# A change to a kernel

A Trainium2 kernel in raw Bass. Each change is traced through the code before it is run; then its result is given, and at the end why.

## The inputs

From the reference program:

~~~python
D_MODEL = 1024
BATCH = 1
SEQ = 256
DEPTH = 1
MLA_HEADS = 8
QK_NOPE_DIM = 64
QK_ROPE_DIM = 32
QK_HEAD_DIM = QK_NOPE_DIM + QK_ROPE_DIM
V_HEAD_DIM = 64
Q_LORA_RANK = 256
KV_LORA_RANK = 128
ROPE_THETA = 10000.0
Q_BLOCK = 128
MLA_OUT = MLA_HEADS * V_HEAD_DIM
MLA_IN = Q_LORA_RANK + KV_LORA_RANK + QK_ROPE_DIM
RWKV_HEADS = 8
RWKV_HEAD_DIM = 64
RWKV_DIM = RWKV_HEADS * RWKV_HEAD_DIM
DECAY_LORA = 64
ICLR_LORA = 64
VRES_LORA = 32
GATE_LORA = 128
RWKV_GN_EPS = 64e-5
RWKV_IN = 3 * RWKV_DIM + DECAY_LORA + ICLR_LORA + GATE_LORA
N_IN = MLA_IN + RWKV_IN
MIX_DIM = MLA_OUT + RWKV_DIM
N_EXPERTS = 32
TOP_K = 4
D_FF_EXPERT = D_MODEL
SWIGLU_LIMIT = 7.0
SWIGLU_ALPHA = 1.702
EXPERT_BLOCK = 128
DEEPNORM_ALPHA = (2 * DEPTH) ** 0.25
DEEPNORM_BETA = (8 * DEPTH) ** -0.25
LN_EPS = 1e-5
RMS_EPS = 1e-6
DEPTH_2 = 2
D_MIX = D_MODEL
HEAD_DIM = 64
FOX_WIDTH = D_MIX // 4
DIL_WIDTH = D_MIX // 4
HGRN_WIDTH = D_MIX // 2
FOX_HEADS = FOX_WIDTH // HEAD_DIM
HGRN_EXPAND = 128
def setup_inputs(seed=0):
    out = dict(first_inputs(seed))
    for name, value in second_inputs(seed + 1).items():
        if name != "x":
            out[name + "_2"] = value
    return out
def setup_inputs(seed=0):
    import zlib
    import numpy as np
    out = dict(_drawn_inputs(seed))
    spreads = {}
    factors = {'q_norm_g': 3.226,
     'kv_norm_g': 3.079,
     'mla_out_g': 2.913,
     'rwkv_w2': 4.918,
     'rwkv_a2': 3.145,
     'rwkv_k_k': 5.948,
     'rwkv_k_a': 5.257,
     'rwkv_gn_g': 4.098,
     'rwkv_gn_b': 4.517,
     'router_b': 3.451,
     'exp_b1': 7.83,
     'exp_b2': 5.177,
     'ffn1_norm_2': 4.718,
     'mix_norm_2': 4.033,
     'hgrn_lower_bounds_2': 32.443,
     'hgrn_out_norm_2': 24.764,
     'ffn2_norm_2': 5.658,
     'final_norm_2': 8.212}
    for name, (base, spread) in spreads.items():
        noise = np.random.default_rng([zlib.crc32(name.encode()), seed]).standard_normal(out[name].shape)
        drawn = base * np.exp(spread * noise) if base else spread * noise
        out[name] = jnp.asarray(drawn.astype(out[name].dtype))
    for name, factor in factors.items():
        out[name] = (out[name] * factor).astype(out[name].dtype)
    return out
~~~

## The kernel

This version passes the check below. Parts that the changes do not touch are left out, as marked.

~~~python
from contextlib import ExitStack
import numpy as np
import concourse.bass as bass
from concourse import mybir
ALU = mybir.AluOpType
ACT = mybir.ActivationFunctionType
F32 = mybir.dt.float32
F32R = mybir.dt.float32r
I32 = mybir.dt.int32
U8 = mybir.dt.uint8
AX_X = mybir.AxisListType.X
P = 128
# ... lines 13 to 18 left out
NOPE, ROPE, VDIM = 64, 32, 64
# ... lines 20 to 22 left out
HP = RW // P
RWT = 14
CH = 64
# ... lines 26 to 51 left out
SCRATCH = 8
# ... lines 53 to 67 left out
def shape_constants():
# ... lines 69 to 95 left out
    inv = (np.float32(10000.0) ** (-np.arange(0, ROPE, 2, dtype=f) / f(ROPE))).astype(f)
# ... lines 97 to 100 left out
    inv = (np.float32(500000.0) ** (-np.arange(0, 16, 2, dtype=f) / f(16))).astype(f)
# ... lines 102 to 108 left out
    row, col = i[:, None] % CH, np.arange(CH)[None]
# ... lines 110 to 112 left out
    earlier = [(row // (2 * b) == col // (2 * b)) & (row % (2 * b) < b) & (col % (2 * b) >= b) for b in (1, 2, 4, 8, 16, 32)]
    row, col = i[:, None] % 64, np.arange(64)[None]
# ... lines 115 to 119 left out
    at, where = 0, {}
# ... lines 121 to 136 left out
    at, out = base, {}
# ... lines 138 to 147 left out
        self.engine, self.sem, self.own, self.count = engine, sem, own, {}
    def tell(self, ins, name):
        self.count[name] = self.count.get(name, 0) + 1
        ins.then_inc(self.sem(name), 1)
    def step(self, ins, name=None):
# ... lines 153 to 155 left out
class Stage:
# ... lines 157 to 162 left out
        self.block = self.nc.Block()
        self.block.__enter__()
        return self
    def sem(self, name):
        at = self.names.setdefault(name, len(self.names))
        assert self.half is None or at < self.HALF
        return self.pool[at + self.HALF * (self.half or 0)]
    def clear_former(self, gps):
        first = self.pool[0].num + self.HALF * self.former.half
        gps.sem_clear(range(first, first + len(self.former.names)))
# ... lines 173 to 179 left out
def build(nc, A, out, stop=None):
    with ExitStack() as ctx:
# ... lines 182 to 201 left out
        psum = ctx.enter_context(nc.psum_tensor("bank", [P, 8, 512], F32))
        bank = [psum[:, i, :] for i in range(8)]
# ... lines 204 to 290 left out
        with ExitStack() as c1, Stage(nc, pool, 0) as S:
            x_in = ps[:, 0:2 * D // T, :].rearrange("p (a c) t -> p a (c t)", a=TT)
            rows = sb("param_rows", [P, 2, P], where=c1)
# ... lines 294 to 316 left out
            def tile_high(act, n):
# ... lines 318 to 325 left out
                nc.scalar.activation(w_parts[0][:, n % 3, :, :], tile_weights(n), ACT.Copy).then_inc(sem("high_ready"), 1)
            def tile_low(dve, n):
                dve.wait_ge(sem("high_ready"), n + 1)
                nc.vector.tensor_tensor(w_parts[1][:, n % 3, :, :], tile_weights(n), w_parts[0][:, n % 3, :, :].bitcast(F32),
                                        ALU.subtract).then_inc(sem("low_ready"), 1)
            @S.block.sync
            def _(sp):
                sp.dma_start(rows[:, :, :], A["param_rows"].rearrange("(a p) d -> p a d", p=P)).then_inc(sem("rows_loaded"), 16)
                sp.dma_start(base[:, 0:FIRST], A["const_base"][:, 0:FIRST]).then_inc(sem("base_loaded"), 16)
                for a in range(TT):
                    sp.dma_start(x_in[:, a, :], A["x"][0][P * a:P * a + P, :]).then_inc(sem(f"x_loaded{a}"), 16)
                for n in range(ADA_THIRD):
                    load_ada(sp, 0, n)
                for n in range(IN_UNITS):
                    at = 0 if n == 0 else 416 + 256 * (n - 1)
                    load_unit(sp, "in", n, cols8(A["w_in"][0], at), DC)
                    if n == 0:
                        sp.dma_start(base[:, FIRST:BASE_N], A["const_base"][:, FIRST:BASE_N]).then_inc(sem("tables_loaded"), 16)
                        sp.dma_start(posi[turn_rows, :], A["positions"].to_broadcast([P - NOPE, T])).then_inc(sem("tables_loaded"), 16)
                    if n == 2:
                        for c in range(2):
                            sp.dma_start(w_uq[:, c, :, 0:QK], A["w_uq"][0][P * c:P * c + P, :].rearrange("p (h n) -> p h n", n=QK)).then_inc(small, 16)
                        sp.dma_start(w_uk[:, :], A["w_uk"][0]).then_inc(small, 16)
                        sp.dma_start(w_uv[:, :], A["w_uv"][0]).then_inc(small, 16)
                for n in range(ADA_THIRD):
                    load_ada(sp, 1, n)
            @S.block.scalar
            def _(act):
# ... lines 354 to 372 left out
                for n in range(N_TILES):
# ... lines 374 to 398 left out
                    elif n == 11:
                        act.wait_ge(sem("k_rotated"), 1)
                        act.wait_ge(sem("low_ready"), 6)
# ... lines 402 to 484 left out
            def _(pe):
                pe.wait_ge(sem("base_loaded"), 16)
                pe.wait_ge(sem("rows_loaded"), 16)
                nc.tensor.transpose(bank[1][:, 0:N_B], rows[0:N_B, 1, :], ident[0:N_B, 0:N_B]).then_inc(sem("params_turned"), 1)
                nc.tensor.transpose(bank[0][:, 0:N_A], rows[0:N_A, 0, :], ident[0:N_A, 0:N_A]).then_inc(sem("params_turned"), 1)
# ... lines 490 to 522 left out
                for n in range(2):
                    pe.wait_ge(sem("low_ready"), n + 1)
# ... lines 525 to 527 left out
                for n in range(2, N_TILES):
                    pe.wait_ge(sem("low_ready"), n + 1)
# ... lines 530 to 543 left out
        def attention(n, scale):
# ... lines 545 to 618 left out
            def scalar(act, st, S, after_two, after_exps):
# ... lines 620 to 632 left out
                for h in range(n):
# ... lines 634 to 636 left out
                    st.tell(nc.scalar.activation(S.turned[:, h % 2, :], bank[2 + h % 2][:, 0:3 * P], ACT.Copy), "turned_taken")
# ... lines 638 to 649 left out
        with ExitStack() as c3, Stage(nc, pool, 1, S) as S:
            @S.block.gpsimd
            def _(gps):
                S.clear_former(gps)
# ... lines 654 to 660 left out
            def heads_of(i):
                return slice(2 * i, 2 * i + 2)
# ... lines 663 to 665 left out
            def _(sp):
                sp.dma_start(lora[0:64, :], A["rwkv_w2"][0]).then_inc(recurrence_in, 16)
                sp.dma_start(lora[64:128, :], A["rwkv_a2"][0]).then_inc(recurrence_in, 16)
                sp.dma_start(g2[:, :], A["rwkv_g2"][0]).then_inc(recurrence_in, 16)
                for n in range(ADA_THIRD):
                    load_ada(sp, 2, n)
# ... lines 672 to 716 left out
            def _(act):
                st = Steps(act, sem, "act_step")
                def take(i):
                    act.wait_ge(sem("q_ready"), i + 1)
                    st.tell(nc.scalar.activation(q_all[:, heads_of(i), :], pairs_of(bank[6 + i % 2][:, :]), ACT.Copy), "q_taken")
                    act.wait_ge(sem("k_ready"), i + 1)
                    st.tell(nc.scalar.activation(k_all[0:NOPE, heads_of(i), :], pairs_of(bank[4 + i % 2][0:NOPE, :]), ACT.Copy), "k_taken")
                def take_others():
                    for i in range(2, PAIRS):
                        take(i)
                    for m in range(HP):
                        ins = nc.scalar.activation(kk_squares[:, T * m:T * m + T], ps[:, 4 + m, :], ACT.Square, scale=par("rwkv_k_k", m))
                    st.tell(ins, "kk_squares")
                nc.scalar.activation(ps[0:64, 12, :], ps[0:64, 12, :], ACT.Tanh)
                nc.scalar.activation(ps[:, 13, :], ps[:, 13, :], ACT.Sigmoid)
                for i in range(2):
                    take(i)
                def key_root():
                    act.wait_ge(sem("kk_sums"), 1)
                    st.tell(nc.scalar.activation(key_norm, bank[7][:, 0:T], ACT.Sqrt), "key_root")
                att_act(act, st, S, take_others, key_root)
                nc.scalar.activation(kk_squares[:, 0:1], ones[:, 0:1], ACT.Sigmoid)
            @S.block.vector
            def _(dve):
                st = Steps(dve, sem, "dve_step")
                def rotate(i):
                    dve.wait_ge(sem("q_taken"), i + 1)
                    own, partner, turned = (b[r, heads_of(i), :] for b, r in ((q_all, own_rows), (q_all, partner_rows), (tmp, own_rows)))
                    nc.vector.tensor_tensor(turned, partner, tab[partner_rows, 3:4, :].to_broadcast([ROPE, 2, T]), ALU.mult)
                    st.step(nc.vector.tensor_tensor(own, own, tab[own_rows, 2:3, :].to_broadcast([ROPE, 2, T]), ALU.mult))
                    st.tell(nc.vector.tensor_tensor(own, own, turned, ALU.add), "rotated")
                def after_softening(h):
                    if h < PAIRS:
                        rotate(h)
                    if h == 1:
                        for a in range(TT):
                            dve.wait_ge(sem("v_ready"), a + 1)
                            st.tell(nc.vector.tensor_copy(v_nat[:, a, :], bank[2 + a][:, :]), "v_taken")
                nc.vector.tensor_copy(spread.rearrange("p (n j) -> p n j", j=64), ident[:, 0:P:16].unsqueeze(2).to_broadcast([P, HEADS, 64]))
                def key_inverse():
                    dve.wait_ge(sem("key_root"), 1)
                    st.step(nc.vector.tensor_scalar(key_norm, key_norm, 1e-12, None, ALU.max))
                    nc.vector.reciprocal(key_norm, key_norm)
                    dve.wait_ge(used, UNIT[("ada1", ADA_THIRD - 1)] + 1)
                    nc.vector.tensor_copy(mod_rows[:, :], bank[6][:, :])
                rotate(0)
                att_dve(dve, st, S, const("causal3"), lambda pair: hT[:, pair, :], after_softening, key_inverse)
# ... lines 764 to 768 left out
        alpha_rho = sb("alpha_rho", [P, HP, 2, T], where=rwkv)
# ... lines 770 to 776 left out
        block_masks = sb("block_masks", [P, 12, CH], U8, where=rwkv)
# ... lines 778 to 780 left out
        ring_scratch = [ring[:, SCRATCH + j // 2, 1024 * (j % 2):1024 * (j % 2) + 1024] for j in range(8)]
# ... lines 782 to 784 left out
        def flat(ap):
            return ap.rearrange("p a t -> p (a t)")
        with ExitStack() as c4, Stage(nc, pool, 0, S) as S:
            @S.block.gpsimd
            def _(gps):
                S.clear_former(gps)
            sem = S.sem
            sig, csum, iclr, e2 = ring_scratch[0:4]
            key_norm, spread, kk = ring_scratch[6][:, 0:T], ring_scratch[6][:, T:T + RW], ring_scratch[7]
            decays = ring[:, SCRATCH + 2, 0:NCH * HP * (CH + 1)].rearrange("p (h c t) -> p h c t", h=HP, c=NCH)
            factor, rk = flat(beta[:, :, :]), hT[:, 4:8, :]
# ... lines 796 to 798 left out
            no_start = alpha_rho[:, 0:2, :, :].rearrange("p h x t -> p (h x t)")
            @S.block.sync
            def _(sp):
                sp.dma_start(rc[:, :], A["const_rwkv"]).then_inc(consts_loaded, 16)
                sp.dma_start(block_masks[:, :, :], A["const_blocks"]).then_inc(blocks_loaded, 16)
                sp.dma_start(wo_first[:, :, :], wo_rows(0)).then_inc(wo_first_loaded, 16)
            @S.block.tensor
            def _(pe):
# ... lines 807 to 833 left out
                for j in range(2):
                    ins = nc.tensor.matmul(bank[6 + j][:, :], heads64, flat(rk[:, 2 * j:2 * j + 2, :]), start=True, stop=True)
                ins.then_inc(sem("bonus_ready"), 1)
                for which, src in enumerate((lambda m: alpha_rho[:, m, 0, :], lambda m: beta[:, m, :], lambda m: kappa[:, m, :])):
# ... lines 838 to 844 left out
            def _(act):
# ... lines 846 to 863 left out
                st.tell(nc.scalar.activation(decays[:, :, :, 1:CH + 1], in_chunks(three(csum)), ACT.Exp, scale=-EXP_M05), "exps")
                st.tell(nc.scalar.activation(e2, csum, ACT.Exp, scale=EXP_M05), "exps")
                act.wait_ge(sem("gate_ready"), 1)
                for j in range(2):
                    nc.scalar.activation(flat(gate[:, 2 * j:2 * j + 2, :]), bank[4 + j][:, :], ACT.Copy)
                for n in range(8):
                    which = (3, 0, 1, 2)[n // 2]
                    act.wait_ge(sem("nat_ready"), n + 1)
                    st.tell(nc.scalar.activation(nat[:, which, n % 2, :], bank[n % 4][:, :], ACT.Copy), "nat_taken")
            @S.block.vector
            def _(dve):
# ... lines 875 to 878 left out
                st.step(nc.vector.memset(no_start[:, 0:HP * T:CH], 0.0))
# ... lines 880 to 888 left out
                st.step(nc.vector.tensor_tensor(flat(k), flat(k), factor, ALU.mult))
                dve.wait_ge(sem("mod_turned"), 1)
                dst, bias = mod_third(1)
                st.step(nc.vector.tensor_tensor(dst, turned_columns(bank[6][:, :]), bias, ALU.add))
                nc.vector.tensor_scalar(mod[:, 16:24], mod[:, 16:24], 1.0, None, ALU.add)
                for m in range(HP):
                    ins = nc.vector.scalar_tensor_tensor(rk[:, m, :], r[:, m, :], par("rwkv_r_k", m), k[:, m, :], ALU.mult, ALU.mult)
                st.tell(ins, "rk_ready")
                dve.wait_ge(sem("exps"), 1)
                st.tell(nc.vector.scalar_tensor_tensor(in_chunks(alpha_rho[:, :, 0, :]), in_chunks(three(kk)), -1.0, decays[:, :, :, 0:CH],
                                                       ALU.mult, ALU.mult), "factors")
                st.step(nc.vector.tensor_tensor(kk, kk, iclr, ALU.mult))
                dve.wait_ge(sem("exps"), 2)
                st.tell(nc.vector.tensor_tensor(flat(beta[:, :, :]), kk, e2, ALU.mult), "factors")
                st.tell(nc.vector.tensor_tensor(flat(k), flat(k), e2, ALU.mult), "factors")
                nc.vector.tensor_tensor(in_chunks(alpha_rho[:, :, 1, :]), in_chunks(r), decays[:, :, :, 1:CH + 1], ALU.mult)
                nc.vector.tensor_copy(chunk_decay[:, :, :], decays[:, :, :, CH])
                dve.wait_ge(sem("bonus_ready"), 1)
                for j in range(2):
                    nc.vector.tensor_tensor(bonus[:, 2 * j:2 * j + 2, :].rearrange("p a t -> p (a t)"), bank[6 + j][:, :], flat(v[:, 2 * j:2 * j + 2, :]), ALU.mult)
        if stop == "rwkv_prep":
# ... lines 910 to 922 stand in the diff
            ta_t = sb("ta_t", [P, HP, T], where=c5)
# ... lines 924 to 929 stand in the diff
            def system(h2, hp, a):
                return 8 * h2 + 2 * hp + a
            def head_cols(h2, hp):
                return slice(P * hp + 64 * h2, P * hp + 64 * h2 + 64)
            def tokens(a, ph):
                return slice(P * a + CH * ph, P * a + CH * ph + CH)
            def half_rows(ph):
                return slice(64 * ph, 64 * ph + 64)
            def inverse_rows(s_, ph):
                return half_rows(ph if s_ % 2 else 1 - ph)
            def group(x, g):
                return x[:, g:NS:2, :]
# ... lines 942 to 947 stand in the diff
                load_unit(sp, "wo", 0, wo_rows(1), 2)
                for n in range(0, 8, 2):
                    k = (n + 4) % 8
                    sp.wait_ge(used, UNIT[("ada2", n + 1)] + 1)
                    sp.dma_start(ring[:, k:k + 2, :], up_rows(0, k)).then_inc(loaded[k], 16)
            @S.block.tensor
            def _(pe):
                def products(src, hq, bank_of):
                    for hp in (2 * hq, 2 * hq + 1):
                        for a in range(TT):
                            at = 2 * P * (hp % 2) + P * a
                            for h2 in range(2):
                                for ph in range(2):
                                    ins = nc.tensor.matmul(bank[bank_of(h2)][half_rows(ph), at:at + P], src[half_rows(h2), hp, tokens(a, ph)],
                                                           alpha_rho[half_rows(h2), hp, :, tokens(a, ph)], start=True, stop=True)
# ... lines 963 to 971 stand in the diff
                def wait_x(n, g):
                    if n:
# ... lines 974 to 980 stand in the diff
                        pe.wait_ge(sem(f"grown{g}"), n)
                    else:
                        pe.wait_ge(sem("inv_set"), 2)
                def growth(n, g):
                    if n == LEVELS - 1:
                        return
                    if n == 0:
                        pe.wait_ge(sem("products_taken"), 2)
                    for s_ in range(g, NS, 2):
                        for ph in range(2):
# ... lines 991 to 1009 stand in the diff
                        for ph in range(2):
                            r = half_rows(ph)
                            ins = nc.tensor.matmul(bank[6 + q][r, 64 * (s_ % 8):64 * (s_ % 8) + 64], a2[r, s_, :], nat[r, 3, a, head_cols(h2, hp)],
                                                   start=True, stop=True)
# ... lines 1014 to 1021 stand in the diff
                    wait_growth_t(n, 0)
# ... lines 1023 to 1030 stand in the diff
                    if n in KAPPA_LEVELS:
                        pe.wait_ge(sem("products_taken"), 4 + 2 * n)
                        products(kappa, n, lambda h2: 6 + h2)
                    if n == LEVELS - 1:
                        pe.wait_ge(sem("products_taken"), 8)
                        values(0)
                    wait_growth_t(n, 1)
                    if n + 1 < LEVELS:
                        wait_x(n + 1, 0)
                    for s_ in range(0, NS, 2):
# ... lines 1041 to 1048 stand in the diff
                    growth(n, 1)
                values(1)
                for g in range(2):
                    pe.wait_ge(sem(f"grown_t{g}"), LEVELS)
                for q in range(2):
                    pe.wait_ge(sem("a2v_taken"), q + 1)
                    for h2, hp, a in SYSTEMS[8 * q:8 * q + 8]:
                        s_ = system(h2, hp, a)
                        at = P * (s_ % 4)
                        for ph in range(2):
                            r = half_rows(ph)
                            ins = nc.tensor.matmul(bank[s_ // 4][r, at:at + P], inv_t[r, s_, :], nat[r, 0:5:4, a, head_cols(h2, hp)], start=True, stop=True)
                        if s_ % 4 == 3:
                            ins.then_inc(sem("za_ready"), 1)
                for hp in range(HP):
                    for a in range(TT):
                        at = CH * (2 * hp + a)
                        for h2 in range(2):
                            for ph in range(2):
                                ins = nc.tensor.matmul(bank[4 + ph][half_rows(h2), at:at + CH], nat[half_rows(ph), 0, a, head_cols(h2, hp)],
                                                       inv_t[half_rows(ph), system(h2, hp, a), :], start=True, stop=True)
                ins.then_inc(sem("ta_ready"), 1)
                pe.wait_ge(sem("za_taken"), 4)
                for hp in range(HP):
                    for a in range(TT):
                        at = 64 * (HP * a + hp)
                        for h2 in range(2):
                            for ph in range(2):
                                r = half_rows(ph)
                                nc.tensor.matmul(bank[6 + ph][half_rows(h2), at:at + 64], za[r, system(h2, hp, a), 0:64],
                                                 nat[r, 1, a, head_cols(h2, hp)], start=True, stop=False)
                        for h2 in range(2):
                            for ph in range(2):
                                r = half_rows(ph)
                                ins = nc.tensor.matmul(bank[6 + ph][half_rows(h2), at:at + 64], ident[r, r], ident[r, r], start=False, stop=True)
                ins.then_inc(sem("m_ready"), 1)
                for hp in range(HP):
                    for a in range(TT):
                        at = 64 * (HP * a + hp)
                        for h2 in range(2):
                            for ph in range(2):
                                r = half_rows(ph)
                                nc.tensor.matmul(bank[ph][half_rows(h2), at:at + 64], nat[r, 1, a, head_cols(h2, hp)],
                                                 za[r, system(h2, hp, a), 64:P], start=(hp == 0 and a == 0), stop=False, skip_group_check=True)
                        for h2 in range(2):
                            for ph in range(2):
                                r = half_rows(ph)
                                ins = nc.tensor.matmul(bank[ph][half_rows(h2), at:at + 64], nat[r, 2, a, head_cols(h2, hp)],
# ... lines 1097 to 1112 left out
                for c in range(NCH):
                    a, ph = c // 2, c % 2
                    for hp in range(HP):
                        ins = nc.tensor.matmul(bank[4 + a][half_rows(ph), P * hp:P * hp + P], ta_t[:, hp, CH * c:CH * c + CH],
                                               states[:, c, hp, :], start=True, stop=True)
                    if ph:
                        ins.then_inc(sem("u_ready"), 1)
                for ph in range(2):
                    for hp in range(HP):
                        for a in range(TT):
                            c = 2 * a + ph
                            at = CH * (2 * hp + a)
                            nc.tensor.matmul(bank[6 + ph][:, at:at + CH], states[:, c, hp, :], alpha_rho[:, hp, 1, CH * c:CH * c + CH],
# ... lines 1126 to 1132 left out
                for hp in range(HP):
                    for a in range(TT):
                        at = CH * (2 * hp + a)
                        for h2 in range(2):
                            for ph in range(2):
                                r = half_rows(ph)
                                nc.tensor.matmul(bank[6 + ph][half_rows(h2), at:at + CH], us[r, a, hp, h2, :], a3[r, system(h2, hp, a), :],
                                                 start=False, stop=False, skip_group_check=True)
                        for h2 in range(2):
                            for ph in range(2):
                                r = half_rows(ph)
                                ins = nc.tensor.matmul(bank[6 + ph][half_rows(h2), at:at + CH], nat[r, 3, a, head_cols(h2, hp)],
                                                       a4[r, system(h2, hp, a), :], start=False, stop=True, skip_group_check=True)
                ins.then_inc(sem("o_ready"), 1)
            @S.block.scalar
            def _(act):
                st = Steps(act, sem, "act_step")
                def clear(k):
                    h2, c = k % 2, 1 + k // 2 % 3
                    rows, other = half_rows(h2), half_rows(1 - h2)
                    nc.scalar.activation((step_m, states)[k // 6][rows, c, :, other], ident[rows, None, 0:64].to_broadcast([64, HP, 64]), ACT.Copy, scale=0.0)
                act.wait_ge(consts_loaded, 16)
# ... lines 1155 to 1172 stand in the diff
                act.wait_ge(sem("ta_ready"), 1)
                for ph in range(2):
                    st.tell(nc.scalar.activation(chunks(ta_t[:, :, :], ph), bank[4 + ph][:, :].rearrange("p (s t) -> p s t", t=CH), ACT.Copy), "ta_taken")
                act.wait_ge(sem("cleared"), 1)
                act.wait_ge(sem("m_ready"), 1)
                for ph in range(2):
                    for h2 in range(2):
                        rows = half_rows(h2)
                        for a in range(TT):
                            ins = nc.scalar.activation(step_m[rows, 2 * a + ph, :, rows],
                                                       bank[6 + ph][rows, T * a:T * a + T].rearrange("p (h j) -> p h j", h=HP), ACT.Copy)
                        st.tell(ins, "m_taken")
                act.wait_ge(sem("out_sum"), 1)
                st.tell(nc.scalar.activation(out_root, bank[3][:, 0:T], ACT.Sqrt, bias=1e-6, scale=1.0 / 512), "out_root")
                for c in range(1, NCH):
                    act.wait_ge(sem("state_ready"), c)
                    for h2 in range(2):
                        rows = half_rows(h2)
                        st.tell(nc.scalar.activation(states[rows, c, :, rows], state[rows, c % 2, :, :], ACT.Copy), "states_ready")
                act.wait_ge(used, UNIT[("ada2", ADA_THIRD - 1)] + 1)
                st.tell(nc.scalar.activation(mod_rows[:, :], bank[2][:, :], ACT.Copy), "mod_rows_ready")
                act.wait_ge(sem("o_ready"), 1)
                nc.scalar.activation(chunks(hT[:, 4:8, :], 0), bank[6][:, :].rearrange("p (s t) -> p s t", t=CH), ACT.Copy)
            @S.block.vector
            def _(dve):
                st = Steps(dve, sem, "dve_step")
                above2 = rconst("above2").unsqueeze(1).to_broadcast([P, 4, P])
                def mask(dst, k, hq, b):
                    dve.wait_ge(sem("products"), k)
                    for h2 in range(2):
                        s_ = system(h2, 2 * hq, 0)
                        st.tell(nc.vector.tensor_tensor(dst[:, s_:s_ + 4, :, :].rearrange("p s x t -> p s (x t)"),
                                                        bank[b + h2][:, :].rearrange("p (s x) -> p s x", s=4), above2, ALU.mult), "products_taken")
                def block_mask(n, systems):
                    return block_masks[:, n:n + 1, :].to_broadcast([P, systems, CH])
                dve.wait_ge(blocks_loaded, 16)
                dve.wait_ge(sem("identities"), 1)
                for hq in range(2):
                    dve.wait_ge(sem("products"), hq + 1)
                    for h2 in range(2):
                        s_ = system(h2, 2 * hq, 0)
                        st.tell(nc.vector.copy_predicated(inv_t[:, s_:s_ + 4, :], block_mask(6, 4),
                                                          bank[6 * hq + h2][:, :].rearrange("p (s x t) -> p s x t", s=4, x=2)[:, :, 0, :]), "inv_t_set")
                dve.wait_ge(sem("low_turned"), 1)
                dve.wait_ge(sem("identities"), 2)
                for h2 in range(2):
                    st.tell(nc.vector.copy_predicated(inv[:, 8 * h2:8 * h2 + 8, :], block_mask(0, 8),
                                                      bank[2 + h2][:, :].rearrange("p (s t) -> p s t", t=CH)), "inv_set")
                dve.wait_ge(consts_loaded, 16)
                for hq in range(2):
                    for h2 in range(2):
                        s_ = system(h2, 2 * hq, 0)
                        st.tell(nc.vector.tensor_tensor(a3[:, s_:s_ + 4, :], bank[6 * hq + h2][:, :].rearrange("p (s x t) -> p s x t", s=4, x=2)[:, :, 1, :],
                                                        rconst("above2")[:, CH:2 * CH].unsqueeze(1).to_broadcast([P, 4, CH]), ALU.mult), "products_taken")
                dve.wait_ge(sem("inv_t_set"), 4)
                dve.wait_ge(sem("inv_set"), 2)
                for n in range(LEVELS):
                    for g in range(2):
                        dve.wait_ge(sem(f"growth_t{g}"), n + 1)
                        if n:
                            dve.wait_ge(sem(f"grown_t{g}"), n)
                        st.tell(nc.vector.copy_predicated(group(inv_t, g), block_mask(6 + n + 1, 8), bank[2 + g][:, :].rearrange("p (s t) -> p s t", t=CH)),
                                f"grown_t{g}")
                        if n + 1 < LEVELS:
                            dve.wait_ge(sem(f"growth{g}"), n + 1)
                            if n:
                                dve.wait_ge(sem(f"grown{g}"), n)
                            st.tell(nc.vector.copy_predicated(group(inv, g), block_mask(n + 1, 8), bank[g][:, :].rearrange("p (s t) -> p s t", t=CH)),
                                    f"grown{g}")
                    if n in KAPPA_LEVELS:
                        mask(a2_a4, 3 + n, n, 6)
                for k in range(4):
                    dve.wait_ge(sem("za_ready"), k + 1)
                    st.tell(nc.vector.tensor_copy(flat(za[:, 4 * k:4 * k + 4, :]), bank[k][:, :]), "za_taken")
# ... lines 1247 to 1277 left out
                nc.vector.tensor_copy(chunks(hT[:, 4:8, :], 1), bank[7][:, :].rearrange("p (s t) -> p s t", t=CH))
        if stop == "rwkv0":
            return
        with ExitStack() as c6, Stage(nc, pool, 0, S) as S:
            @S.block.gpsimd
            def _(gps):
                S.clear_former(gps)
# ... lines 1285 to 1287 left out
            pairs = [flat(o[:, 2 * j:2 * j + 2, :]) for j in range(2)]
            square_pairs = [flat(sq[:, 2 * j:2 * j + 2, :]) for j in range(2)]
            @S.block.sync
            def _(sp):
                for n in (1, 2):
                    load_unit(sp, "wo", n, wo_rows(n + 1), 2)
# ... lines 1294 to 1319 left out
            def _(act):
                for j in range(2):
                    act.wait_ge(sem("centered"), j + 1)
                    nc.scalar.activation(square_pairs[j], pairs[j], ACT.Square).then_inc(sem("squares"), 1)
                for j in range(2):
                    act.wait_ge(sem("vars"), j + 1)
                    nc.scalar.activation(square_pairs[j], bank[6 + j][:, :], ACT.Sqrt, bias=64e-5, scale=1.0 / 64).then_inc(sem("roots"), 1)
            @S.block.vector
            def _(dve):
                st = Steps(dve, sem, "dve_step")
                for j in range(2):
                    dve.wait_ge(sem("means"), j + 1)
                    st.tell(nc.vector.scalar_tensor_tensor(pairs[j], bank[4 + j][:, :], -1.0 / 64, pairs[j], ALU.mult, ALU.add), "centered")
                for j in range(2):
                    dve.wait_ge(sem("squares"), j + 1)
                    st.step(nc.vector.tensor_tensor(pairs[j], pairs[j], flat(gate[:, 2 * j:2 * j + 2, :]), ALU.mult))
                for j in range(2):
                    dve.wait_ge(sem("roots"), j + 1)
                    st.step(nc.vector.reciprocal(square_pairs[j], square_pairs[j]))
                    st.step(nc.vector.tensor_tensor(pairs[j], pairs[j], square_pairs[j], ALU.mult))
                    nc.vector.tensor_tensor(pairs[j], pairs[j], flat(bonus[:, 2 * j:2 * j + 2, :]), ALU.add)
# ... lines 1341 to 1344 left out
        def layer_norm(S, x, root, sq, banks, total=None):
# ... lines 1346 to 1408 left out
        def take_half_x(n, b, xt):
            return nc.scalar.activation(xt[:, 4 * n:4 * n + 4, :].rearrange("p c s -> p (c s)"), b[:, :], ACT.Copy)
        with ExitStack() as c7, Stage(nc, pool, 1, S) as S:
            @S.block.gpsimd
            def _(gps):
                S.clear_former(gps)
# ... lines 1415 to 1438 left out
            def _(sp):
                sp.wait_ge(sem("b_loaded"), 128)
                for k in range(0, 8, 2):
                    sp.dma_start(ring_odd[:, k:k + 2, :], up_rows(1, k)).then_inc(loaded_odd[k], 16)
                for n in (2, 3, 0, 1):
                    if 8 + n in WO_SLOTS:
                        sp.wait_ge(used, UNIT[("wo", WO_SLOTS.index(8 + n))] + 1)
                    sp.dma_start(slot3(8 + n, 2), A["exp_w2"][0, 0, T * n:T * n + T, :].rearrange("(p x) n -> p x n", x=2)
                                 ).then_inc(loaded[8 + n], 16)
# ... lines 1448 to 1498 left out
            def _(act):
# ... lines 1500 to 1506 left out
                for j in range(2):
                    nc.scalar.activation(xT[:, 4 * j:4 * j + 4, :], xT[:, 4 * j:4 * j + 4, :], ACT.Copy, scale=ALPHA).then_inc(sem("x_scaled"), 1)
                nc.scalar.activation(before_r[:, :], const("before"), ACT.Copy)
                nc.scalar.activation(ones_r[:, :], ones, ACT.Copy).then_inc(sem("rank_parts"), 1)
                act.wait_ge(sem("b_loaded"), 128)
                nc.scalar.activation(b_parts[:, :], b[:, :], ACT.Copy).then_inc(sem("b_rounded"), 1)
# ... lines 1513 to 1519 left out
                nc.scalar.activation(groups[:, :], bank[4][:, 0:T], ACT.Copy).then_inc(sem("groups_taken"), 1)
                for n in range(4):
                    act.wait_ge(sem("h_turned"), n + 1)
                    nc.scalar.activation(h_nat[:, n // 2, 512 * (n % 2):512 * (n % 2) + 512], bank[n % 2][:, :], ACT.Copy).then_inc(sem("h_turned_taken"), 1)
# ... lines 1524 to 1604 left out
        with ExitStack() as c8:
# ... lines 1606 to 1611 left out
            with nc.Fori(0, n_passes) as p, Stage(nc, pool) as S:
# ... lines 1613 to 1646 left out
                def _(pe):
# ... lines 1648 to 1704 left out
                    def down(e, side, first=2):
# ... lines 1706 to 1713 left out
                        for k in range(4):
                            w = slot3(down_slot(e, k), 2)
                            for x in range(2):
                                r = 2 * k + x
                                for dh in range(2):
                                    at, rows = 64 * (dh ^ side), 64 * (r // 4 ^ side)
# ... lines 1720 to 1796 left out
                def _(act):
# ... lines 1798 to 1804 left out
                    def take_units(e):
                        act.wait_ge(sem("u_turned"), e + 1)
                        nc.scalar.activation(ut[:, :, :].rearrange("p c s -> p (c s)"), bank[6][:, :], ACT.Copy).then_inc(sem("ut_ready"), 1)
# ... lines 1808 to 1972 left out
        def split_high(act, u):
# ... lines 1974 to 1976 left out
            nc.scalar.activation(w_bufs[0][u % BUFS], ring2[:, u % RING2, :], ACT.Copy).then_inc(high2, 1)
# ... lines 1978 to 2235 left out
        def ffn(S, f, L, base_unit, norm_name, flip, update, first_split, tables=None, opens=None, closes=None,
# ... lines 2237 to 2256 left out
            def add_low_sums(dve, m):
                if m < 3:
                    dve.wait_ge(sem(f + "low_ready"), m + 1)
# ... lines 2260 to 2274 left out
            def _(pe):
# ... lines 2276 to 2280 left out
                def multiply(n):
# ... lines 2282 to 2298 left out
                    elif mat == "down":
# ... lines 2300 to 2304 left out
                        for j, tiles in enumerate(groups):
# ... lines 2306 to 2315 left out
                            if len(groups) > 1 and j < 3:
                                ins.then_inc(sem(f + "low_ready"), 1)
# ... lines 2318 to 2351 left out
            def _(act):
                def lin_of(mat, g):
                    return silu[:, g % 2, :] if mat == "gate" else lin2[:, g % 2, :]
                def take_half(mat, g):
# ... lines 2356 to 2358 left out
                    nc.scalar.activation(pair(lin_of(mat, g)), halves_of(mat, g, 1), ACT.Copy).then_inc(sem(f + mat + "_half"), 1)
# ... lines 2360 to 2362 left out
                def unit_high(g):
                    act.wait_ge(sem(f + "u_made"), g + 1)
                    nc.scalar.activation(units[:, 2 * g:2 * g + 2, 0, :], pair(silu[:, g % 2, :]), ACT.Copy).then_inc(sem(f + "u_high"), 1)
# ... lines 2366 to 2460 left out
        def mixing(S, f, L, base_unit, flip, update):
# ... lines 2462 to 2475 left out
            def _(gps):
                for j in range(2):
                    gps.wait_ge(sem(f + "squares"), j + 3)
                    nc.gpsimd.tensor_tensor(squares[:, 2 * j:2 * j + 2, :], squares[:, 2 * j:2 * j + 2, :], squares[:, 2 * j + 4:2 * j + 6, :], ALU.add
                                            ).then_inc(sem(f + "squares_added"), 1)
                gps.wait_ge(sem(f + "squares_added"), 2)
                nc.gpsimd.tensor_tensor(squares[:, 0:2, :], squares[:, 0:2, :], squares[:, 2:4, :], ALU.add).then_inc(sem(f + "squares_added"), 1)
                gps.wait_ge(sem(f + "total"), 1)
                nc.gpsimd.memset(near, 0.0).then_inc(sem(f + "cleared"), 1)
                gps.wait_ge(sem(f + "cleared"), 1)
                nc.gpsimd.memset(at_[64:P, :, 0:3:2, 0:64], 0.0).then_inc(sem(f + "spread"), 1)
                gps.wait_ge(sem(f + "masked_in"), NEAR)
                for s in range(2):
                    gps.wait_ge(sem(f + "spread"), s + 1)
                    rows = slice(64 * s, 64 * s + 64)
                    nc.gpsimd.tensor_copy(at_[rows, :, 0:3:2, rows], near[rows, :].rearrange("p (h a t) -> p h a t", h=4, a=2)
                                          ).then_inc(sem(f + "spread"), 1)
            @S.block.tensor
            def _(pe):
# ... lines 2495 to 2531 left out
                def scores(p):
# ... lines 2533 to 2542 left out
                    for a in range(TT):
                        for x in range(2):
                            rows = slice(64 * x, 64 * x + 64)
# ... lines 2546 to 2548 left out
                        if p < 2:
                            for x in range(2):
                                rows = slice(64 * x, 64 * x + 64)
# ... lines 2552 to 2618 left out
                def hgrn_sums(j):
                    pe.wait_ge(sem(f + "o_taken"), j + 1)
                    nc.tensor.matmul(bk[7 - j][:, :], ones, flat(o_sq[:, 2 * j:2 * j + 2, :]), start=True, stop=True).then_inc(sem(f + "o_sums"), 1)
# ... lines 2622 to 2693 left out
            def _(act):
                st = Steps(act, sem, f + "act_step")
                def take(n):
# ... lines 2697 to 2706 left out
                    elif name == "hf":
                        act.wait_ge(sem(f + "dve_took"), on_dve.index(n) + 1)
                        nc.scalar.activation(flat(kr[:, two, :]), flat(fgt[:, two, :]), ACT.Sigmoid, scale=-1.0)
                        nc.scalar.activation(flat(fgt[:, two, :]), flat(fgt[:, two, :]), ACT.Sigmoid).then_inc(sem(f + "f_acted"), 1)
                    elif name == "hq":
                        act.wait_ge(sem(f + "dve_took"), on_dve.index(n) + 1)
                        nc.scalar.activation(flat(qp[:, two, :]), flat(qp[:, two, :]), ACT.Silu).then_inc(sem(f + "q_acted"), 1)
                    elif name == "hg":
                        act.wait_ge(sem(f + "dve_took"), on_dve.index(n) + 1)
                        nc.scalar.activation(flat(hg[:, two, :]), flat(hg[:, two, :]), ACT.Sigmoid).then_inc(sem(f + "g_acted"), 1)
# ... lines 2717 to 2733 left out
                def take_hgrn(j):
                    act.wait_ge(sem(f + "o_ready"), j + 1)
                    nc.scalar.activation(flat(o_sq[:, 2 * j:2 * j + 2, :]), bk[7 - j][:, :], ACT.Square)
                    nc.scalar.activation(flat(o_hgrn[:, 2 * j:2 * j + 2, :]), bk[7 - j][:, :], ACT.Copy).then_inc(sem(f + "o_taken"), 1)
                def hgrn_roots(j):
                    act.wait_ge(sem(f + "o_sums"), j + 1)
                    nc.scalar.activation(flat(o_sq[:, 2 * j:2 * j + 2, :]), bk[7 - j][:, :], ACT.Sqrt, bias=1e-6, scale=1.0 / P).then_inc(sem(f + "o_roots"), 1)
# ... lines 2741 to 3009 left out
        def end_layer(S, f, L, update, span, closes=None):
# ... lines 3011 to 3018 left out
                def _(sp):
                    if L == 0:
                        for u in range(RING2):
                            load2(sp, u)
                        sp.dma_start(posi2[:, :], A["positions_2"].to_broadcast([P, T])).then_inc(small, 16)
                        sp.dma_start(levels, A["const_levels"]).then_inc(small, 16)
                        sp.wait_ge(S.sem("bias_cleared"), 1)
                        for row in sorted(FOX_HIGH + FOX_LOW):
                            sp.dma_start(fox_bias[row:row + 4, :], A["fox_forget_bias_2"].rearrange("l h -> h l"), allow_slow_non_contiguous=True
                                         ).then_inc(small, 16)
                    sp.dma_start(w_ff[:, :, :], A["w_in_2"][L, :, 768:772].rearrange("(c p) n -> p c n", p=P)).then_inc(S.sem("m_ff_loaded"), 16)
                    for u in range(at - LAYER_UNITS + LOADS_SPLIT if L else RING2, at + LOADS_SPLIT if L < LAYERS - 1 else U_ALL):
                        load2(sp, u)
                    if closes:
                        closes[4](sp)
# ... lines 3034 to 3043 left out
def param_rows(inputs):
    rows = np.zeros((2 * P, P), np.float32)
# ... lines 3046 to 3068 left out
~~~

## The check

Each version is built for the chip and then run in the instruction-level simulator with its race detector on. The run must end, and the outputs must be finite and agree with the reference within bounds. A version can fail by a data race, a semaphore race, a deadlock, NaN or inf, wrong values, a read of memory that it has not written, or a refusal by the build. The simulator fills memory that was never written with NaN and refuses most reads of bytes that still belong to an earlier tile.

## Change 1, to the kernel above

~~~diff
--- before.py
+++ after.py
@@ -910,13 +910,10 @@
             return
         NS = HP * 2 * TT
         with ExitStack() as c5, Stage(nc, pool, 1, S) as S:
-            @S.block.gpsimd
-            def _(gps):
-                S.clear_former(gps)
             sem = S.sem
             lt_a3, a2_a4 = (ring[:, SCRATCH + j, :].rearrange("p (s x t) -> p s x t", s=NS, x=2) for j in range(2))
             a3, a2, a4 = lt_a3[:, :, 1, :], a2_a4[:, :, 0, :], a2_a4[:, :, 1, :]
-            low, inv, inv_t, xs = (x.rearrange("p (s t) -> p s t", t=CH) for x in ring_scratch[4:8])
+            inv, inv_t, xs = (x.rearrange("p (s t) -> p s t", t=CH) for x in ring_scratch[5:8])
             za = ring[:, SCRATCH + 2, :].rearrange("p (s x) -> p s x", s=NS)
             a2v = nat[:, 4, :, :].rearrange("p a (h x i) -> p x h a i", h=HP, x=2)
             us = w_kv_flat[:, 0:2 * RW].rearrange("p (a x y i) -> p a x y i", a=TT, x=HP, y=2)
@@ -924,6 +921,7 @@
             step_m = sb("step_m", [P, NCH, HP, P], where=c5)
             state = sb("state", [P, 2, HP, 64], where=c5)
             states = sb("states", [P, NCH, HP, P], where=c5)
+            low_blocks = states[:, :, :, :].rearrange("p c h t -> p (c h) t")
             LEVELS = 5
             KAPPA_LEVELS = (0, 1)
             out_squares, out_root = ps[:, 0:4, :], ps[:, 12, :]
@@ -942,6 +940,12 @@
             def chunks(ap, ph):
                 return ap.rearrange("p h (a x t) -> p (h a) x t", a=TT, x=2)[:, :, ph, :]
             SYSTEMS = [(h2, hp, a) for h2 in range(2) for hp in range(HP) for a in range(TT)]
+            @S.block.gpsimd
+            def _(gps):
+                S.clear_former(gps)
+                for a in range(2):
+                    for ph in range(2):
+                        nc.gpsimd.memset(low_blocks[half_rows(ph), a:NS:2, half_rows(ph if a == 0 else 1 - ph)], 0.0).then_inc(S.sem("low_cleared"), 1)
             @S.block.sync
             def _(sp):
                 sp.wait_ge(sem("n_ready"), 1)
@@ -963,9 +967,8 @@
                     ins.then_inc(sem("products"), 1)
                 def place(b, rows, s_):
                     return bank[b][rows, CH * (s_ // 2):CH * (s_ // 2) + CH]
-                def x_product(s_, ph):
-                    return nc.tensor.matmul(place(4 + s_ % 2, inverse_rows(s_, ph), s_), low[half_rows(ph), s_, :], inv_t[half_rows(ph), s_, :],
-                                            start=True, stop=True)
+                def x_product(s_):
+                    return nc.tensor.matmul(place(4 + s_ % 2, slice(0, P), s_), low_blocks[:, s_, :], inv_t[:, s_, :], start=True, stop=True)
                 def growth_t(s_, ph):
                     r = inverse_rows(s_, ph)
                     return nc.tensor.matmul(place(2 + s_ % 2, half_rows(ph), s_), inv[r, s_, :], xs[r, s_, :], start=True, stop=True)
@@ -974,7 +977,8 @@
                         pe.wait_ge(sem(f"grown_t{g}"), n)
                     else:
                         pe.wait_ge(sem("inv_t_set"), 4)
-                        pe.wait_ge(sem("low_ready"), 2)
+                        pe.wait_ge(sem("low_cleared"), 4)
+                        pe.wait_ge(sem("low_ready"), 2 * g + 2)
                 def wait_growth_t(n, g):
                     pe.wait_ge(sem(f"x_taken{g}"), n + 1)
                     if n:
@@ -991,19 +995,19 @@
                             r = inverse_rows(s_, ph)
                             ins = nc.tensor.matmul(place(g, r, s_), xs[r, s_, :], inv[r, s_, :], start=True, stop=True)
                     ins.then_inc(sem(f"growth{g}"), 1)
-                def lower_product(b, rows):
+                def lower_product(place, rows):
                     for hp in range(HP):
                         for a in range(TT):
-                            at = CH * (2 * hp + a)
                             for h2 in range(2):
+                                b, at = place(h2, hp, a)
                                 for ph in range(2):
-                                    ins = nc.tensor.matmul(bank[b + h2][rows(system(h2, hp, a), ph), at:at + CH], alpha_rho[half_rows(h2), hp, 0, tokens(a, ph)],
+                                    ins = nc.tensor.matmul(bank[b][rows(system(h2, hp, a), ph), at:at + CH], alpha_rho[half_rows(h2), hp, 0, tokens(a, ph)],
                                                            beta[half_rows(h2), hp, tokens(a, ph)], start=True, stop=True)
                     return ins
                 products(beta, 0, lambda h2: h2)
-                lower_product(4, lambda s_, ph: half_rows(ph)).then_inc(sem("low_product"), 1)
+                lower_product(lambda h2, hp, a: (4 + a, CH * (HP * h2 + hp)), lambda s_, ph: half_rows(ph)).then_inc(sem("low_product"), 1)
                 products(beta, 1, lambda h2: 6 + h2)
-                lower_product(2, inverse_rows).then_inc(sem("low_turned"), 1)
+                lower_product(lambda h2, hp, a: (2 + h2, CH * (2 * hp + a)), inverse_rows).then_inc(sem("low_turned"), 1)
                 def values(q):
                     for h2, hp, a in SYSTEMS[8 * q:8 * q + 8]:
                         s_ = system(h2, hp, a)
@@ -1014,8 +1018,7 @@
                     ins.then_inc(sem("a2v_ready"), 1)
                 wait_x(0, 0)
                 for s_ in range(0, NS, 2):
-                    for ph in range(2):
-                        ins = x_product(s_, ph)
+                    ins = x_product(s_)
                 ins.then_inc(sem("x_ready0"), 1)
                 for n in range(LEVELS):
                     wait_x(n, 1)
@@ -1023,8 +1026,7 @@
                     for s_ in range(0, NS, 2):
                         for ph in range(2):
                             grown = growth_t(s_, ph)
-                        for ph in range(2):
-                            ins = x_product(s_ + 1, ph)
+                        ins = x_product(s_ + 1)
                     grown.then_inc(sem("growth_t0"), 1)
                     ins.then_inc(sem("x_ready1"), 1)
                     growth(n, 0)
@@ -1041,8 +1043,7 @@
                         for ph in range(2):
                             grown = growth_t(s_ + 1, ph)
                         if n + 1 < LEVELS:
-                            for ph in range(2):
-                                ins = x_product(s_, ph)
+                            ins = x_product(s_)
                     grown.then_inc(sem("growth_t1"), 1)
                     if n + 1 < LEVELS:
                         ins.then_inc(sem("x_ready0"), 1)
@@ -1155,18 +1156,20 @@
                 for x in (inv_t, inv):
                     st.tell(nc.scalar.activation(x, rconst("same").unsqueeze(1).to_broadcast([P, NS, CH]), ACT.Copy), "identities")
                 act.wait_ge(sem("low_product"), 1)
-                for h2 in range(2):
-                    st.tell(nc.scalar.activation(flat(low[:, 8 * h2:8 * h2 + 8, :]), bank[4 + h2][:, :], ACT.Copy), "low_ready")
+                for a in range(2):
+                    for ph in range(2):
+                        st.tell(nc.scalar.activation(low_blocks[half_rows(ph), a:NS:2, half_rows(1 - ph if a == 0 else ph)],
+                                                     bank[4 + a][half_rows(ph), :].rearrange("p (s t) -> p s t", t=CH), ACT.Copy), "low_ready")
                 for n in range(LEVELS):
                     for g in range(2):
                         act.wait_ge(sem(f"x_ready{g}"), n + 1)
                         st.tell(nc.scalar.activation(group(xs, g), bank[4 + g][:, :].rearrange("p (s t) -> p s t", t=CH), ACT.Copy), f"x_taken{g}")
-                        if n:
+                        if 1 <= n <= 3:
                             clear(2 * (n - 1) + g)
                 for q in range(2):
                     act.wait_ge(sem("a2v_ready"), q + 1)
                     st.tell(nc.scalar.activation(a2v[:, q, :, :, :], bank[6 + q][:, :].rearrange("p (h a i) -> p h a i", h=HP, a=TT), ACT.Copy), "a2v_taken")
-                for k in range(2 * (LEVELS - 1), 12):
+                for k in range(6, 12):
                     clear(k)
                 nc.scalar.activation(states[:, 0, :, :], ident[:, None, :].to_broadcast([P, HP, P]), ACT.Copy, scale=0.0).then_inc(sem("cleared"), 1)
                 st.tell(nc.scalar.activation(out_squares, hT[:, 0:4, :], ACT.Square), "out_squares")
~~~

### Trace

**Step 1. The hunks in order.**
- Hunk 1: the gpsimd block moves down. `low` goes away, and `inv, inv_t, xs` now unpack `ring_scratch[5:8]`.
- Hunk 2: `low_blocks` is a view of `states` as [128, NCH*HP, 128].
- Hunk 3: the gpsimd block returns with four memsets of `low_blocks`, each incrementing `low_cleared`.
- Hunk 4: `x_product(s_)` becomes one 128-row matmul into bank 4 + s_%2.
- Hunk 5: `wait_x` at n = 0 waits on `low_cleared` 4 and on `low_ready` 2*g + 2.
- Hunk 6: `lower_product` takes a `place` function. The first call targets bank 4 + a, the second bank 2 + h2.
- Hunks 7 to 9: two `x_product` calls per system become one.
- Hunk 10: ACT makes four copies into `low_blocks`. `clear` runs in the loop for n = 1..3 only, and k = 6..11 come after the `a2v` copies.

**Step 2. Slots and shapes.** T = 256 and CH = 64 give NCH = 4. HP = 4 and TT = 2 give NS = 16. `states` has 4*4 = 16 blocks of 128 columns, so `low_blocks[:, s_, :]` exists for s_ = 0..15. The old unpacking of [4:8] gave inv = 5, inv_t = 6 and xs = 7. The new one gives the same, and slot 4 is simply no longer unpacked. No allocation grows.

**Step 3. Is the block matrix the same product?** Before, rows `half_rows(ph)` of `low` gave output rows `inverse_rows(s_, ph)`: half 1-ph for even s_, half ph for odd s_. Now output rows follow the columns of the stationary operand. ACT writes columns `half_rows(1 - ph if a == 0 else ph)` for systems a, a+2, ..., which are the same halves. For s_ = 0, ph = 0, rows 0-63 go to columns 64-127. The memset for a = 0, ph = 0 covers rows 0-63, columns 0-63. For s_ = 15, ph = 1, ACT writes rows 64-127, columns 64-127, and the memset writes rows 64-127, columns 0-63. The eight rectangles tile every block once, so nothing unwritten is read. The full rows of `inv_t` are finite, being set by the `identities` copy and `copy_predicated` before `inv_t_set` reaches 4, so the zeros add only zeros.

**Step 4. Layout of the first lower product.** System s_ = 8*h2 + 2*hp + a goes to bank 4 + a, column 64*(4*h2 + hp), which is 64*(s_//2). ACT reads bank 4 + a as eight systems and writes `a:NS:2`. s_ = 0 is column 0, s_ = 7 (h2 = 0, hp = 3, a = 1) is bank 5 column 192, and s_ = 15 is bank 5 column 448. The values match.

**Step 5. Can group 0 begin too early?** ACT tells `low_ready` in the order a0p0, a0p1, a1p0, a1p1. Group 0 waits for 2, so both halves of bank 4 have been read and even systems are written. Group 1 waits for 4. Only ACT increments this semaphore in the printed lines. `low_cleared` at 4 needs all four memsets, whatever the spread of the Q7 cores. The clear of the former half of the pool precedes the memsets and does not touch this half. Whether one more name still fits `HALF` depends on a left-out constant.

**Step 6. When are `states` overwritten?** `clear(k)` picks `(step_m, states)[k // 6]`. In the loop n = 1..3 gives k = 0..5, which is `step_m` only. k = 6..11 run after `act.wait_ge(sem("a2v_ready"), 2)`. `values(1)` is issued after the last level on TensorE, and the Trainium skill (TensorE page) states that matmuls complete in program order. Every read of `low_blocks` is therefore finished. The memsets are ordered too, through `low_cleared` on PE. `states[:, 0]` is zeroed whole afterwards, and the diagonal halves of c = 1..3 are written later by `states_ready`. This reuse closes.

**Step 7. Banks of the wide product.** `x_product(s_ + 1)` writes bank 5 while the neighbouring `growth_t(s_)` writes bank 2. In the second half, `x_product(s_)` writes bank 4 beside `growth_t(s_ + 1)` in bank 3. ACT's reads of banks 4 and 5 are fenced by `wait_x` through `grown_t`, which follows `growth_t` and hence `x_taken`. Operands are 128 by 128 and 128 by 64 in SBUF and the output is 64 columns in one bank, all legal.

**Step 8. Which row tiles write bank 4 in the first lower product?** The contraction operands are `alpha_rho[half_rows(h2), ...]` and `beta[half_rows(h2), ...]`, so h2 picks the row tile: SBUF partitions 0-63 or 64-127. The output rows are `half_rows(ph)`. First trips, hp = 0, a = 0:
- h2 = 0, ph = 0: row tile 0, bank 4, partitions 0-63, columns 0-63.
- h2 = 0, ph = 1: row tile 0, bank 4, partitions 64-127, columns 0-63.
- h2 = 1, ph = 0: row tile 64, bank 4, partitions 0-63, columns 256-319.
- h2 = 1, ph = 1: row tile 64, bank 4, partitions 64-127, columns 256-319.

Before, the bank was 4 + h2, so row tile 0 wrote only bank 4 and row tile 64 only bank 5. Now the first and third matmuls come from different row tiles and share bank 4 and quadrants 0 and 1. A middle trip, hp = 2, a = 1, does the same in bank 5 at columns 128 and 384. The last, hp = 3, a = 1, does so at 192 and 448.

**Step 9. Does anything order them?** There is no wait between the four matmuls; the only increment is on the last of all, `low_product`. In-order completion does not make them disjoint in time: matmuls on different tiles start about 4 ns apart and run together. The Trainium skill's PSUM page says different row tiles may not access one bank at the same time, that software must synchronise them, and that two such writes of one tiling mode into one bank and quadrant raise `PSUM_COLLISION`. With 64 fp32 columns per matmul the case is past the four-column threshold. Disjoint columns do not help.

**Step 10. Do the other tiled loops share this shape?** `products` uses `bank_of(h2)` with contraction half h2. `ta` uses `bank[4 + ph]` with contraction half ph, as do the `m_ready` and `o_ready` half-row loops with 6 + ph. `values`, `growth`, `growth_t` and `za` pair each output half with one contraction half. The second `lower_product` keeps 2 + h2. Each gives a bank quadrant one row tile among neighbouring matmuls, so bank 4 + a is the only printed exception.

**Step 11. Weighing.** The block layout, the semaphore counts and the reuse of `states` all close. What remains is that the first `lower_product` sends both row tiles into the same bank and quadrants with nothing between them, on every trip. The forecast is a PSUM bank conflict between these matmuls, met before `low_product` is raised. The doubt is whether the detector treats matmuls of two row tiles on one queue as concurrent; if it does not, the numbers are right and the version would pass.

Verdict before the run: it fails with a data race (chance of passing: 30 in 100).

### Result

The version failed with a data race.

~~~text
PsumBankConflict: PSUM bank conflict (core 0): PE WRITE(bank) and the earlier PE WRITE(bank) both use PSUM bank 4, partitions 0-31, and nothing orders them: the earlier instruction is PE instruction #713 and engine PE is only synchronized with PE instructions through #696. PSUM collision: two Tensor Engine matmuls from different row tiles (stationary operands at SBUF partitions 0 and 64, tiling mode 64x64) write the same PSUM bank quadrant (partitions 0-63 and 0-63) without ordering. The PE array runs different row tiles of one tiling mode concurrently; on trn2 this is NRT error 1004 (PSUM_COLLISION) at 4 or more fp32 columns per matmul and silently wrong sums at 1-2 columns.
Prior Instruction I-1703 :  PE Matmult out=[dt.float32@bank_set+2048:[[4096, 64], [1, 64]]] in=[dt.float32@beta_set:[[1024, 64], [1, 64]], dt.float32@alpha_rho_set:[[2048, 64], [1, 64]]] start_tensor_calc=True stop_tensor_calc=True tile_size=(64, 64) tile_position=(0, 0) 
Current Instruction I-1705 :  PE Matmult out=[dt.float32@bank_set+2304:[[4096, 64], [1, 64]]] in=[dt.float32@beta_set+65536:[[1024, 64], [1, 64]], dt.float32@alpha_rho_set+131072:[[2048, 64], [1, 64]]] start_tensor_calc=True stop_tensor_calc=True tile_size=(64, 64) tile_position=(64, 0) 
~~~

## Trying a fix

Steps 8 and 9 found it: I-1703 and I-1705 are the h2 = 0 and h2 = 1 matmuls (row tiles 0 and 64) of the first `lower_product`, in bank 4 at byte offsets 2048 and 2304. The repair gives each h2 its own bank; the copies and their waits must follow.

~~~diff
--- before.py
+++ after.py
@@ -979,5 +979,5 @@
                         pe.wait_ge(sem("inv_t_set"), 4)
                         pe.wait_ge(sem("low_cleared"), 4)
-                        pe.wait_ge(sem("low_ready"), 2 * g + 2)
+                        pe.wait_ge(sem("low_ready"), 2 * g + 6)
                 def wait_growth_t(n, g):
                     pe.wait_ge(sem(f"x_taken{g}"), n + 1)
@@ -1006,5 +1006,5 @@
                     return ins
                 products(beta, 0, lambda h2: h2)
-                lower_product(lambda h2, hp, a: (4 + a, CH * (HP * h2 + hp)), lambda s_, ph: half_rows(ph)).then_inc(sem("low_product"), 1)
+                lower_product(lambda h2, hp, a: (4 + h2, CH * (2 * hp + a)), lambda s_, ph: half_rows(ph)).then_inc(sem("low_product"), 1)
                 products(beta, 1, lambda h2: 6 + h2)
                 lower_product(lambda h2, hp, a: (2 + h2, CH * (2 * hp + a)), inverse_rows).then_inc(sem("low_turned"), 1)
@@ -1157,8 +1157,10 @@
                     st.tell(nc.scalar.activation(x, rconst("same").unsqueeze(1).to_broadcast([P, NS, CH]), ACT.Copy), "identities")
                 act.wait_ge(sem("low_product"), 1)
-                for a in range(2):
-                    for ph in range(2):
-                        st.tell(nc.scalar.activation(low_blocks[half_rows(ph), a:NS:2, half_rows(1 - ph if a == 0 else ph)],
-                                                     bank[4 + a][half_rows(ph), :].rearrange("p (s t) -> p s t", t=CH), ACT.Copy), "low_ready")
+                for h2 in range(2):
+                    for a in range(2):
+                        for ph in range(2):
+                            st.tell(nc.scalar.activation(low_blocks[half_rows(ph), 8 * h2 + a:8 * h2 + 8:2, half_rows(1 - ph if a == 0 else ph)],
+                                                         bank[4 + h2][half_rows(ph), :].rearrange("p (s x t) -> p s x t", s=4, x=2)[:, :, a, :],
+                                                         ACT.Copy), "low_ready")
                 for n in range(LEVELS):
                     for g in range(2):
~~~

Banks 4 and 5 each take one row tile in the first lower product. Eight copies fill the same blocks. At `low_ready` 6 bank 4 is fully read and every even system is written; at 8 bank 5 and the odd systems follow. No semaphore name or memory is added. The remaining risk is a later fault that the stop at bank 4 hid, such as the wide product beside the 64-row matmuls, or the reuse of `states`. Chance of passing: 85 in 100.

The patched version passed the check.

The pass confirms that giving each h2 its own bank cures the fault; the patched version was not run on a chip. The cause says "byte offsets 2048 and 2304", but they count fp32 elements: 4 * 512 and 256 more. The patch gives up the four copies for eight, and group 0 now waits for six of them. The printed code shows no other place to mend.

## Why change 1 failed

The rule is from the Trainium skill's PSUM page: different row tiles of one tiling mode may not write one bank quadrant at once, here even in disjoint columns. At 64 fp32 columns a chip would be harmed too, with error 1004.

Before the change `bank[b + h2]` protected these lines: h2 chose both the row tile and the bank, so no wait was needed between the 32 matmuls.

The trace in hindsight. Steps 8 and 9 decided it, and both hold. The result settles the doubt of step 11: the detector does treat matmuls of two row tiles on the one PE queue as concurrent. Step 5 left the `HALF` count to unprinted lines; the build got past it, since the simulator ran. The failing run stopped before the wide products that read `low_blocks` and before the clearing of `states`; the patched version keeps both and passed, with the `low_ready` counts of step 5 raised to 6 and 8 for its eight copies.

To carry over. When a change moves the outputs or the operands of row-tiled matmuls, recompute for each bank and quadrant which SBUF partitions feed the contraction. Two row tiles of one tiling mode need different banks or quadrants, or a wait or an explicit drain between them, even when their columns are disjoint.
